# A change to a kernel

A Trainium2 kernel in Tile. Each change is traced through the code before it is run; then its result is given, and at the end why.

## The inputs

From the reference program:

~~~python
D_MODEL = 1024
BATCH = 1
SEQ = 512
DEPTH = 2
N_MEM = 256
NORM_EPS = 1e-6
NEG_INF = -1e30
ATTN_BLOCK = 128
LRU_WIDTH = 1024
LRU_BLOCKS = 16
LRU_BLOCK_DIM = LRU_WIDTH // LRU_BLOCKS
CONV_WIDTH = 4
LRU_C = 8.0
LRU_A_MIN = 0.9
LRU_A_MAX = 0.999
DIL_GROUPS = ((128, 1), (512, 4), (2048, 16))
DIL_HEADS = 4
DIL_HEAD_DIM = 128
DIL_WIDTH = DIL_HEADS * DIL_HEAD_DIM
DIL_QKV = len(DIL_GROUPS) * DIL_WIDTH
MEM_HEADS = 4
MEM_HEAD_DIM = 64
MEM_WIDTH = MEM_HEADS * MEM_HEAD_DIM
NSA_HEADS = 16
NSA_KV_GROUPS = 2
NSA_HEADS_PER_GROUP = NSA_HEADS // NSA_KV_GROUPS
NSA_HEAD_DIM = 64
NSA_WIDTH = NSA_HEADS * NSA_HEAD_DIM
NSA_KV = NSA_KV_GROUPS * NSA_HEAD_DIM
CMP_BLOCK = 32
CMP_STRIDE = 16
SLC_BLOCK = 64
SLC_TOP_N = 8
WIN_SIZE = 512
PHI_HIDDEN = 256
SEL_FORCE = 1e6
N_EVEN = (DEPTH + 1) // 2
N_ODD = DEPTH // 2
HAWK_IN_SPLITS = (LRU_WIDTH, LRU_WIDTH, DIL_QKV, DIL_QKV, DIL_QKV, DIL_WIDTH, MEM_WIDTH, MEM_WIDTH)
HAWK_IN = sum(HAWK_IN_SPLITS)
MEM_LEN = 256
def setup_inputs(seed=0):
    out = dict(first_inputs(seed))
    for name, value in second_inputs(seed + 1).items():
        if name != "x":
            out[name + "_2"] = value
    return out
def setup_inputs(seed=0):
    import zlib
    import numpy as np
    out = dict(_drawn_inputs(seed))
    spreads = {}
    factors = {'hawk_norm': 5.693,
     'hawk_gate_a_b': 8.0,
     'hawk_gate_x_b': 8.0,
     'hawk_mem_norm': 8.0,
     'nsa_norm': 7.273,
     'nsa_pe_k': 8.0,
     'nsa_pe_v': 2.949,
     'nsa_mem_norm': 8.0,
     'mem_2': 3.609,
     'lambda_q1_2': 4.649,
     'lambda_k1_2': 4.924,
     'lambda_q2_2': 8.0,
     'lambda_k2_2': 6.804,
     'diff_subln_g_2': 38.924,
     'w_mem_kv_2': 3.529,
     'w_br_mem_2': 3.528,
     'router_bias_2': 6.895}
    for name, (base, spread) in spreads.items():
        noise = np.random.default_rng([zlib.crc32(name.encode()), seed]).standard_normal(out[name].shape)
        drawn = base * np.exp(spread * noise) if base else spread * noise
        out[name] = __import__('jax').numpy.asarray(drawn.astype(out[name].dtype))
    for name, factor in factors.items():
        out[name] = (out[name] * factor).astype(out[name].dtype)
    return out
~~~

## The kernel

This version passes the check below. Parts that the changes do not touch are left out, as marked.

~~~python
import math
from contextlib import ExitStack, contextmanager, nullcontext
import concourse.bass as bass
import concourse.tile as tile
from concourse import mybir
from concourse.masks import make_identity
F32 = mybir.dt.float32
F32R = mybir.dt.float32r
BF16 = mybir.dt.bfloat16
I32 = mybir.dt.int32
AF = mybir.ActivationFunctionType
OP = mybir.AluOpType
AX = mybir.AxisListType
PSUM = bass.MemoryType.PSUM
DRAM = bass.MemoryType.DRAM
P = 128
T = 512
D = 1024
BIG = 1e30
INV_FREQ = [
    1.0, 0.7498942017555237, 0.5623413324356079, 0.4216965138912201, 0.3162277638912201,
    0.23713737726211548, 0.17782793939113617, 0.1333521455526352, 0.10000000149011612,
# ... lines 23 to 26 left out
    0.0007498941849917173, 0.000562341301701963, 0.0004216965171508491, 0.0003162277571391314,
    0.00023713737027719617, 0.00017782794020604342, 0.0001333521504420787]
ALPHA = 4.0 ** 0.25
N_OV = 7
ON_PE = [(2, 0), (3, 0)]
RAW = 5, 2
ORDER = (0, 2, 1, 2, 0, 2, 2, 1, 2, 0, 2, 1)
SLOTS = (16 + N_OV) * P
G, V = ("gpsimd", "gpsimd"), ("vector", "vector")
AFFINE = ((G, G), (G, G)), ((G, G), (G, V))
T2 = (26, 29, 45, 22)
def slopes(n):
    return [float(2.0 ** (-8.0 * (i + 1) / n)) for i in range(n)]
class K:
    def __init__(self, tc, I, es):
        self.tc, self.nc, self.I = tc, tc.nc, I
        pool = lambda name, bufs=1, **kw: es.enter_context(tc.tile_pool(name=name, bufs=bufs, **kw))
        self.cp = pool("const")
        self.wp = pool("work")
        self.dp = pool("dram", space=DRAM)
        self.n = self.m = 0
        self.split_end, self.hold = [None, None], None
        self.later, self.last, self.mem_diag = [], None, None
    @contextmanager
    def phase(self, name, t2, e=(), r=0, pj=3, ps=2, pt=2, po=1):
        old = [getattr(self, a, None) for a in ("eh", "ph", "pp", "bufs")]
        self.bufs = {"t2": t2, "e": e, "r": r, "pj": pj, "ps": ps, "pt": pt, "po": po}
        pool = lambda n, **kw: self.tc.tile_pool(name=name + n, bufs=1, reuse_waits="tile", **kw)
        with pool("e") as self.eh, pool("") as self.ph, pool("p", space=PSUM) as self.pp:
            yield
        self.eh, self.ph, self.pp, self.bufs = old
    def t2(self, dt=F32, name="t"):
        return self.ph.tile([P, 512], dt, name=name, tag="t2", bufs=self.bufs["t2"])
    def rt(self, name="r", dt=F32):
        return self.ph.tile([P, 512], dt, name=name, tag="r", bufs=self.bufs["r"])
    def et(self, name="e", dt=F32, u=0):
        return self.eh.tile([P, 1280], dt, name=name, tag=f"e{u}", bufs=self.bufs["e"][u])
    def xt(self):
        t = self.wp.tile([P, 2, 512], F32R, name="x", tag="xt", bufs=8)
        return t[:, 0], t[:, 1]
    def x2(self):
        return [self.t2(F32, "x") for _ in range(2)]
    def keep(self, shape, dt=F32, name="k"):
        return self.wp.tile([P] + list(shape), dt, name=name, tag=name, bufs=1)
    def small(self, shape, dt=F32, name="s", bufs=3):
        return self.ph.tile([P] + list(shape), dt, name=name, tag=name, bufs=bufs)
    def pj(self, name="pj"):
        return self.pp.tile([P, 512], F32, name=name, tag="pj", bufs=self.bufs["pj"])
    def ps(self, name="ps"):
        return self.pp.tile([P, 512], F32, name=name, tag="ps", bufs=self.bufs["ps"])
    def pt(self, name="pt"):
        return self.pp.tile([P, 512], F32, name=name, tag="pt", bufs=self.bufs["pt"])
    def po(self, name="po"):
        return self.pp.tile([P, 512], F32, name=name, tag="po", bufs=self.bufs["po"])
    def hi(self, out, src, scale=1.0, bias=None):
        if bias is not None or not isinstance(scale, float):
            ins = self.nc.scalar.activation(out, src, AF.Identity, bias=0.0 if bias is None else bias, scale=scale)
        elif scale == 1.0:
            ins = self.nc.scalar.copy(out, src)
        else:
            ins = self.nc.scalar.activation(out, src, AF.Copy, scale=scale)
        self.split_end[1] = ins
    @contextmanager
    def after(self, marks):
        with self.tc.issue_after(marks[0].ins), self.tc.issue_after(marks[1].ins):
            yield
    def lo(self, out, src, h, scale=1.0):
        if isinstance(scale, float) and scale == 1.0:
            ins = self.nc.vector.tensor_tensor(out, src, h.bitcast(F32), op=OP.subtract)
        else:
            ins = self.nc.vector.scalar_tensor_tensor(out, src, scale, h.bitcast(F32), op0=OP.mult, op1=OP.subtract)
        self.split_end[0] = ins
    def split(self, src, scale=1.0, name="y"):
        h, l = self.t2(F32R, name + "h"), self.t2(F32R, name + "l")
        n = src.shape[-1]
        self.hi(h[:, :n], src, scale)
        self.lo(l[:, :n], src, h[:, :n], scale)
        return h, l
    @contextmanager
    def behind(self):
        if self.last:
            self.last[1] -= 1
            with self.tc.issue_after(self.last[0].ins):
                yield self.nc.scalar
            if not self.last[1]:
                self.last = None
        else:
            yield self.nc.sync
    def chunk(self, pieces, kt=4):
        raw = self.wp.tile([P, 4, 256], F32, name="wr", tag="wr", bufs=4)
        wh = self.wp.tile([P, 4, 256], F32R, name="wh", tag="wh", bufs=3)
        wl = self.wp.tile([P, 4, 256], F32R, name="wl", tag="wl", bufs=3)
        c = 0
        eng = self.nc.gpsimd if self.last else self.nc.vector
# ... lines 121 to 132 left out
    def wcols(self, W, c0, n=256, k0=0, kt=8):
        out = []
        for k in range(0, kt, 4):
            m = min(4, kt - k)
            r0 = (k0 + k) * P
            ws = W if isinstance(W, list) else [(W, c0, n)]
            h, l = self.chunk([w[r0:r0 + m * P, a:a + b] for w, a, b in ws], m)
            out += [(h[:, i], l[:, i]) for i in range(m)]
        return out
    def mm3(self, ps, a, b, first, last):
        mm = self.nc.tensor.matmul
        mm(ps, a[0], b[0], start=first, stop=False)
        mm(ps, a[0], b[1], start=False, stop=False)
        mm(ps, a[1], b[0], start=False, stop=last)
    def fm(self, w, x, n=512, cols=2):
        for j in range(cols):
            ps = self.pj()
            for k in range(len(w)):
                self.mm3(ps[:, :n], [v[:, j * P:(j + 1) * P] for v in w[k]], [v[:, :n] for v in x[k]],
                         k == 0, k == len(w) - 1)
            yield ps
    def tm(self, w, x, ps):
        n = len(x)
        for k, wk in enumerate(w):
            self.mm3(ps, x[k], wk, k == 0, k == n - 1)
    def tm2(self, w, x, toks, ps):
        n = ps.shape[-1] // len(toks)
        mm = self.nc.tensor.matmul
        for k in range(len(w)):
            for a, tok in enumerate(toks):
                d = ps[:, a * n:(a + 1) * n]
                end = k == len(w) - 1
                mm(d, tok(x[k][0]), w[k][0][:, :n], start=k == 0 and a == 0, stop=False, skip_group_check=True)
                mm(d, tok(x[k][0]), w[k][1][:, :n], start=False, stop=False, skip_group_check=True)
                mm(d, tok(x[k][1]), w[k][0][:, :n], start=False, stop=end, skip_group_check=True)
# ... lines 168 to 181 left out
    def rms(self, xs, q=None, eps=1e-6):
# ... lines 183 to 197 left out
    def turn(self, out, x, diag=None):
        if diag is None:
            self.nc.tensor.transpose(out, x, self.ident)
        else:
            self.nc.tensor.matmul(out, x, diag, start=True, stop=True)
    def features(self, xs, i0, out, g=None, b=None, diag=None):
        nc = self.nc
        c = slice(i0 * P, (i0 + 2) * P)
        for k in range(0, 8, 2):
# ... lines 207 to 211 left out
            for u in range(2):
# ... lines 213 to 225 left out
                else:
                    self.hi(h, src, gk)
                    self.lo(l, src, h, gk)
    def load_x(self, src, i):
        x = self.x2()
        for h in range(2):
            self.nc.sync.dma_start(x[h], src[i * P:(i + 1) * P, h * 512:(h + 1) * 512])
        return x
    def constants(self):
        nc, I, cp = self.nc, self.I, self.cp
        self.ident = cp.tile([P, P], F32, name="ident")
# ... lines 237 to 244 left out
        self.vec = {}
# ... lines 246 to 259 left out
        for r, src, n in srcs:
# ... lines 261 to 263 left out
            dst = cp.tile([P, n], F32, name=f"vec{len(self.vec)}")
# ... lines 265 to 273 left out
    def distances(self, causal):
        nc = self.nc
        t = self.ph.tile([P, 896], F32, name="pd")
        if causal:
            nc.gpsimd.memset(t, 0.0)
        else:
            nc.gpsimd.iota(t, pattern=[[-1, 896]], base=384, channel_multiplier=1, allow_small_or_imprecise_dtypes=True)
        nc.gpsimd.affine_select(t, t, pattern=[[-1, 896]], compare_op=OP.is_ge, fill=BIG if causal else 1e3 * BIG,
                                base=384, channel_multiplier=1)
        return t
    def mk(self, name="mk", dt=F32):
        return self.wp.tile([P, 512], dt, name=name, tag="mk", bufs=6)
    def mem_x(self, name, gain, halves=None, pair=None):
        nc = self.nc
        def own():
            t = self.t2(F32R, "mx")
            return t[:, :256], t[:, 256:]
        pair = pair or own
        xs = []
# ... lines 293 to 298 left out
        if gain is not None:
            if self.mem_diag is None:
                self.mem_diag = self.ph.tile([P, 2, P], F32, name="memd")
# ... lines 302 to 344 left out
    def dup(self, ps, hs, ls):
        for a in range(2):
            src = ps[a * 64:(a + 1) * 64]
            for b in range(2):
                self.hi(hs[a][b * 64:(b + 1) * 64], src)
            for b in range(2):
                self.lo(ls[a][b * 64:(b + 1) * 64], src, hs[a][a * 64:(a + 1) * 64])
    def qstack(self, ps, scale, n=512):
        out = []
        for a in range(2):
            q = self.t2(F32R, "q2")
            src = ps[a * 64:(a + 1) * 64, :n]
            hh = q[a * 64:(a + 1) * 64, :n]
            sc = scale[a] if isinstance(scale, list) else scale
            self.hi(hh, src, sc)
            self.lo(q[(1 - a) * 64:(2 - a) * 64, :n], src, hh, sc)
            out.append(q)
        return out
    def scores(self, ps, q, kh, kl, i, n):
        mm = self.nc.tensor.matmul
        c = slice(i * P, (i + 1) * P)
        if isinstance(q, tuple):
            mm(ps, q[0][:, c], kh[:, :n], start=True, stop=False)
            mm(ps, q[1][:, c], kh[:, :n], start=False, stop=False)
            mm(ps, q[0][:, c], kl[:, :n], start=False, stop=True)
        else:
            mm(ps, q[:, c], kh[:, :n], start=True, stop=False)
            mm(ps, q[:, c], kl[:, :n], start=False, stop=True)
    def softmax_neg(self, e, ps, bias, m, l, scale=1.0):
        nc = self.nc
        nc.vector.tensor_tensor_reduce(out=e, in0=ps, in1=bias, scale=scale, scalar=3e38, op0=OP.add, op1=OP.min,
                                       accum_out=m)
        nc.scalar.activation(e, e, AF.Exp, scale=-1.0, bias=m, accum_out=l)
# ... lines 378 to 404 left out
    def mem_values(self, pts, kv, hd, h, po):
        for j in range(2):
            for b, pt in enumerate(pts):
                self.nc.tensor.matmul(po[b * hd:(b + 1) * hd], kv[2][j][:, (h + b) * hd:(h + b + 1) * hd], pt[j],
                                      start=j == 0, stop=j == 1)
    def silu2(self, ps, n=512):
        nc = self.nc
        t = self.t2(F32, "sz")[:, :n]
        nc.scalar.activation(t, ps, AF.Tanh, scale=0.5)
        nc.vector.scalar_tensor_tensor(t, t, 1.0, ps, op0=OP.add, op1=OP.mult)
        return t
    def out_proj(self, y, W, k0, xs):
        nc = self.nc
        for c in range(0, D, 256):
            w = self.wcols(W, c, k0=k0, kt=len(y))
            for i in range(0, 4, 2):
                ps = self.pj()
                self.tm2(w, y, [lambda v, a=a: v[:, (i + a) * P:(i + a + 1) * P] for a in range(2)], ps)
                for a in range(2):
                    x = xs[i + a][c // 512][:, c % 512:c % 512 + 256]
                    nc.vector.tensor_tensor(x, ps[:, a * 256:(a + 1) * 256], x, op=OP.add)
    def out_pairs(self, y, W, k0, xs, scale, after, each=None):
        nc = self.nc
        side = iter(())
        late = []
# ... lines 430 to 447 left out
        return side
    def put(self, dst, i, x):
        for h in range(2):
            self.nc.sync.dma_start(dst[i * P:(i + 1) * P, h * 512:(h + 1) * 512], x[h])
    def dilated_masks(self):
        nc, cp = self.nc, self.ph
        dx = cp.tile([P, 384], F32, name="dx")
# ... lines 455 to 458 left out
        d1 = cp.tile([P, P], F32, name="d1")
# ... lines 460 to 462 left out
        dm = cp.tile([P, P], I32, name="dm")
        nc.gpsimd.iota(dm, pattern=[[1, P]], base=128, channel_multiplier=-1)
        nc.vector.tensor_scalar(dm, dm, 3, None, op0=OP.bitwise_and)
        d2 = cp.tile([P, P], F32, name="d2")
# ... lines 467 to 469 left out
    def hawk(self, x, after, prep, masks, rest):
        nc, I = self.nc, self.I
        W = I["hawk_w_in"][0]
# ... lines 473 to 491 left out
        xs = [self.load_x(I["x"][0], i) for i in range(4)]
# ... lines 493 to 503 left out
        hb = self.ph.tile([P, 8], F32, name="hb")
        nc.vector.tensor_scalar(hb, self.vec["hawk_gate_x_b", 0], 0.5, None, op0=OP.mult)
        ya = []
        for c4 in range(0, 8, 2):
            at, xi = [], []
            v4 = [self.rt("v") for _ in range(2)]
            for c in range(c4, c4 + 2):
                if c % 2 == 0:
                    xw = self.fm(self.wcols(W, c * P), x)
                xa = self.ph.tile([P, 544], F32, name="xa", tag="xa", bufs=4)
# ... lines 514 to 556 left out
    def dilated(self, W, x, sp, sl, nscale, dx, d1, d2):
# ... lines 558 to 560 left out
        for g in range(3):
# ... lines 562 to 580 left out
            for a in range(2):
                slope = sl[g * 4 + sp * 2 + a]
                bt = self.ph.tile([P, 384], F32, name="bt", tag="bt", bufs=2)
# ... lines 584 to 609 left out
        sd = self.dp.tile([T, 3, 4], F32, name=f"sd{sp}")
# ... lines 611 to 614 left out
        for order in range(2):
# ... lines 616 to 699 left out
    def compress_in(self, psk, psv):
        nc, I = self.nc, self.I
        X = []
# ... lines 703 to 714 left out
    def compress(self, X, out):
        nc, I = self.nc, self.I
        ph = self.po()
        w1 = {}
        for c in range(4):
            for b, name in enumerate(("nsa_phi_k_w1", "nsa_phi_v_w1")):
                raw = self.wp.tile([P, 4, 256], F32, name="wr", tag="wr", bufs=4)
# ... lines 722 to 730 left out
        pt = self.pt()
# ... lines 732 to 754 left out
    def nsa(self, x, src, kv, after, prep):
        nc, I, cp = self.nc, self.I, self.ph
        W = I["nsa_w_in"][0]
        pd = self.distances(False)
        cd = cp.tile([P, 4, 32], F32, name="cd")
# ... lines 760 to 762 left out
        X = self.compress_in(*list(self.fm(self.wcols(W, 1024), x)))
        ksh = [self.ph.tile([P, 544], F32R, name="ksh", tag="xa", bufs=4) for _ in range(2)]
        ksl = [self.ph.tile([P, 544], F32R, name="ksl", tag="xa", bufs=4) for _ in range(2)]
# ... lines 766 to 779 left out
        G = cp.tile([P, 4, 48], F32, name="G")
# ... lines 781 to 783 left out
        pt = self.pt()
# ... lines 785 to 787 left out
        nc.vector.tensor_scalar(G, G, 0.5, 0.5, op0=OP.mult, op1=OP.add)
        Gv = G.rearrange("p i (h b) -> p b h i", b=3)
        vis = cp.tile([P, 1], F32, name="vis")
# ... lines 791 to 821 left out
        xs = [self.load_x(src, i) for i in range(4)]
# ... lines 823 to 825 left out
    def nsa_proj(self, x, W, c, sl, out):
        qs, sz = [], []
        for j, ps in enumerate(self.fm(self.wcols(W, c * 256), x)):
            qs += self.qstack(ps, [-0.125 / sl[c * 4 + 2 * j + a] for a in range(2)])
            yield
        for ps in self.fm(self.wcols(W, 1840 + c * 256), x):
            sz.append(self.silu2(ps))
            if len(sz) == 2:
                out.append((qs, sz))
            yield
# ... lines 836 to 884 left out
    def nsa_values(self, heads, env, yf):
# ... lines 886 to 888 left out
        heads = [(br, *hd) for br, hd in zip((1, 0), heads if len(heads) == 2 else [None] + heads) if hd]
        def values(late):
            for n in range(len(late[0][2])):
                for (br, g, b, es, pair), t, grp in late:
                    o = sum(4 - j for j in grp[:n]) * P
                    j = grp[n]
                    v = vt[j // 2][:, j % 2, br * P + g * 64:br * P + (g + 1) * 64]
                    nc.tensor.matmul(pair["po"][b * 64:(b + 1) * 64, j * P:], v, t[:, o:o + (4 - j) * P],
                                     start=br == 0 and j == 0, stop=False)
        late = None
# ... lines 899 to 930 left out
    def rope_tables(self):
        nc, cp = self.nc, self.cp
        p = self.ph
        pos = p.tile([P, 4], I32, name="pos")
# ... lines 935 to 942 left out
        trig = cp.tile([P, 3, 4, 32], F32, name="trig")
# ... lines 944 to 967 left out
        ls = p.tile([P, 2, 2], F32, name="ls")
        nc.vector.tensor_reduce(ls, lp, axis=AX.X, op=OP.add)
        nc.scalar.activation(ls, ls, AF.Exp)
        self.nlam = cp.tile([P, 2], F32, name="nlam")
# ... lines 972 to 977 left out
        i0 = 2 * ip
# ... lines 979 to 995 left out
        def tok(w, ip):
            ps = self.pj()
            self.tm2(w, x, [lambda u, i=i: u[:, i * P:(i + 1) * P] for i in (2 * ip, 2 * ip + 1)], ps)
            return ps
# ... lines 1000 to 1060 left out
        late = []
# ... lines 1062 to 1075 left out
        on = self.t2(F32, "on")
# ... lines 1077 to 1085 left out
        pt = self.pt()
# ... lines 1087 to 1132 left out
    def mem_branch2(self, kv, x, W):
        y = []
        for c in range(2):
            qs = [self.split(ps, float(128 ** -0.5), "q") for ps in self.fm(self.wcols(W, 4608 + c * 256), x)]
            for a in range(2):
                po = self.po()
                self.mem_values([self.mem_weights(qs[a], kv, 2 * c + a)], kv, 128, 2 * c + a, po)
                y.append(self.split(po))
        return y
    def gated(self, y, wb, gates, m):
        nc = self.nc
        for c in range(4):
            ts = gates(c)
            for j, ps in enumerate(self.fm(self.wcols(wb, c * 256, kt=len(y)), y)):
                t = ts[j]
                nc.vector.scalar_tensor_tensor(t, t, 1.0, ps, op0=OP.add, op1=OP.mult)
                if len(m) <= 2 * c + j:
                    m.append(t)
                else:
                    nc.vector.tensor_tensor(m[2 * c + j], m[2 * c + j], t, op=OP.add)
    def gates(self, b, c, x, W, ts):
        for ps in self.fm(self.wcols(W, 5120 + b * D + c * 256), x):
            t = self.t2(F32, "gt")
            self.nc.scalar.activation(t, ps, AF.Tanh, scale=0.5)
            ts.append(t)
            yield ts
    def gate_fill(self, x, W, ts):
        for c in range(4):
            yield from self.gates(0, c, x, W, ts)
# ... lines 1162 to 1176 left out
    def normal(self, r, st, a, both=False):
        for h in range(2):
            if both and h:
                self.nc.vector.tensor_scalar(r[h], r[h], st[:, 0, a:a + 1], st[:, 1, a:a + 1], op0=OP.subtract, op1=OP.mult)
                continue
            self.nc.scalar.activation(r[h], r[h], AF.Identity, scale=st[:, 1, a:a + 1], bias=st[:, 2, a:a + 1])
    def normal_affine(self, out, r, st, a, gb):
        stt = self.nc.vector.scalar_tensor_tensor
        for h in range(2):
            stt(out[h], r[h], st[:, 0, a:a + 1], gb[0][h], op0=OP.subtract, op1=OP.mult)
            stt(out[h], out[h], st[:, 1, a:a + 1], gb[1][h], op0=OP.mult, op1=OP.add)
    def affine(self, out, n, gb, mul, add):
        for h in range(2):
            mul.tensor_tensor(out[h], n[h], gb[0][h], op=OP.mult)
            add.tensor_tensor(out[h], out[h], gb[1][h], op=OP.add)
    def bcast(self, ap, l=0, q=None):
        ts, q = [], q or self.nc.sync
        for h in range(2):
            t = self.t2(F32, "bc")
            q.dma_start(t, bass.AP(tensor=ap.tensor, offset=ap.offset + l * D + h * 512, ap=[[0, P], [1, 512]]))
            ts.append(t)
        return ts
    def block(self, l, x, src, kv, finish):
        nc, I = self.nc, self.I
        W = I["w_in_2"][l]
        halves = lambda t: [t[:, :512], t[:, 512:]]
        vec = lambda name: self.vec[name, 0][:, l * 8:(l + 1) * 8]
        with self.phase(f"mix{l}", t2=T2[2], e=(4,)):
            self.cm = self.distances(True)
            ts = []
# ... lines 1207 to 1210 left out
            yc = self.conv_branch(l, x, W)
            ya = [self.split(t) for t in ya]
            m = []
            self.gated(ya, I["w_br_attn_2"][l], lambda c: ts[2 * c:2 * c + 2], m)
            self.gated(yc, I["w_br_conv_2"][l], lambda c: list(self.gates(1, c, x, W, []))[-1], m)
            ym = self.mem_branch2(kv, x, W)
            self.gated(ym, I["w_br_mem_2"][l], lambda c: list(self.gates(2, c, x, W, []))[-1], m)
            mg = [self.split(t, 0.5) for t in m]
            gb = [self.bcast(I["ln1_g_2"], l), self.bcast(I["ln1_b_2"], l)]
            xs = [self.load_x(src, i) for i in range(4)]
            x1 = [None] * 4
            pl = self.ps()
            if l == 0:
                mx = self.mem_x("mem_2", None, lambda: halves(self.et("mld")[:, :D]))
            sc = self.keep([4, 16], name="rsc")
            side = self.out_pairs(mg, I["w_out_2"][l], 0, xs, ALPHA, lambda i: self.after_mix(l, xs, i, gb, pl, sc, x1),
                           lambda i, c: self.logits(l, xs, pl, i, c))
            next(side)
            next(side)
# ... lines 1230 to 1232 left out
            kv = self.mem_kv(mx, I["w_mem_kv_2"][1], 128) if l == 0 else None
        with self.phase(f"moe{l}", t2=T2[3], pj=5, ps=0, pt=3, po=0):
            st = [(f, i, self.ln_stats(f[i:i + 2], 1e-5 / ALPHA ** 2)) for i, f in self.moe(l, x1, rt)]
            with self.tc.issue_after(self.last[0].ins):
                gb = [self.bcast(I[n], l, nc.scalar) for n in ("ln2_g_2", "ln2_b_2")]
            for f, i, s in st:
                finish(f, i, s, gb, vec("ln2_g_2"), vec("ln2_b_2"))
        return kv
    def after_mix(self, l, xs, i0, gb, pl, sc, x1):
        nc = self.nc
        tt = nc.vector.tensor_tensor
        st = self.ln_stats(xs[i0:i0 + 2])
        u = self.small([2, 16], name="ru2")
        bc = lambda v: v[:, :, None].to_broadcast([P, 2, 16])
        bt = lambda v: v[:, None, :].to_broadcast([P, 2, 16])
        tt(u, bt(self.wsum[:, l, 0]), bc(st[:, 2]), op=OP.mult)
        tt(u, u, bt(self.wsum[:, l, 1]), op=OP.add)
        yield
        c = slice(i0, i0 + 2)
        tt(sc[:, c], pl[:, i0 * 16:(i0 + 2) * 16].rearrange("p (i e) -> p i e", i=2), bc(st[:, 1]), op=OP.mult)
        tt(sc[:, c], sc[:, c], u, op=OP.add)
        yield
        late = i0 > 0
        for a in range(2):
            x = xs[i0 + a]
            t = self.x2()
            self.normal(x, st, a)
            for v in range(2):
                eng = AFFINE[late][a][v]
                with self.tc.issue_after(self.ranked.ins) if late else nullcontext():
                    getattr(nc, eng[0]).tensor_tensor(t[v], x[v], gb[0][v], op=OP.mult)
                    getattr(nc, eng[1]).tensor_tensor(t[v], t[v], gb[1][v], op=OP.add)
            self.put(self.x1d[l], i0 + a, t)
            h, lo = [self.wp.tile([P, D], F32R, name="x1", tag="xt", bufs=8) for _ in range(2)]
            x1[i0 + a] = h, lo
            for v in range(2):
                o = slice(v * 512, (v + 1) * 512)
                self.hi(h[:, o], t[v])
                with self.tc.issue_after(self.routed.ins) if late else nullcontext():
                    self.lo(lo[:, o], t[v], h[:, o])
    def moe_constants(self):
        nc, cp = self.nc, self.cp
        self.rev = cp.tile([P, 16], F32, name="rev")
        nc.gpsimd.iota(self.rev, pattern=[[-1, 16]], base=16, channel_multiplier=0, allow_small_or_imprecise_dtypes=True)
        self.e128 = cp.tile([P, 16], F32, name="e128")
        nc.gpsimd.iota(self.e128, pattern=[[P, 16]], base=0, channel_multiplier=0, allow_small_or_imprecise_dtypes=True)
        self.iota = cp.tile([P, P], F32, name="iota")
        nc.gpsimd.iota(self.iota, pattern=[[1, P]], base=1, channel_multiplier=0, allow_small_or_imprecise_dtypes=True)
        self.ov = cp.tile([P, N_OV], F32, name="ov")
        nc.gpsimd.iota(self.ov, pattern=[[1, N_OV]], base=0, channel_multiplier=0, allow_small_or_imprecise_dtypes=True)
        self.ones = cp.tile([P, P], BF16, name="ones")
        nc.gpsimd.memset(self.ones, 1.0)
        self.tri = cp.tile([P, P], BF16, name="tri")
        nc.gpsimd.affine_select(self.tri, self.ones, pattern=[[1, P]], compare_op=OP.is_gt, fill=0.0, base=0,
                                channel_multiplier=-1)
        self.one16 = cp.tile([P, 16], F32, name="one16")
        nc.gpsimd.memset(self.one16, 1.0)
        tmp = self.rt("mc").rearrange("p (j k e) -> p j k e", j=4, k=8)
        wrt, wb, one, rb = tmp[:, 0], tmp[:, 1], tmp[:, 2].rearrange("p k e -> p (k e)"), tmp[:, 3, 0]
        ap = self.I["router_bias_2"]
        nc.sync.dma_start(rb, bass.AP(tensor=ap.tensor, offset=ap.offset, ap=[[0, P], [1, 16]]))
        nc.sync.dma_start(wrt, self.I["w_router_2"].rearrange("(k p) e -> p k e", p=P))
        self.wrg = cp.tile([P, 2, 8, 16], F32, name="wrg")
        self.wsum = cp.tile([P, 2, 2, 16], F32, name="wsum")
        nc.gpsimd.memset(one, 1.0)
        for l in range(2):
            for j, name in enumerate(("ln1_g_2", "ln1_b_2")):
                v = self.vec[name, 0][:, l * 8:(l + 1) * 8, None].to_broadcast([P, 8, 16])
                w = wb if j else self.wrg[:, l]
                nc.gpsimd.tensor_tensor(w, wrt, v, op=OP.mult)
                ps = self.pt()
                nc.tensor.matmul(ps[:, :P], one, w.rearrange("p k e -> p (k e)"), start=True, stop=True)
                s = self.wsum[:, l, j]
                nc.vector.tensor_reduce(s, ps[:, :P].rearrange("p (k e) -> p e k", k=8), axis=AX.X, op=OP.add)
                if j:
                    nc.vector.tensor_tensor(s, s, rb, op=OP.add)
        self.yd = self.dp.tile([SLOTS, D], F32, name="yd")
        self.x1d = [self.dp.tile([T, D], F32, name=f"x1d{l}") for l in range(2)]
    def clear_slots(self):
        nc = self.nc
        z = self.rt("zero")
        nc.gpsimd.memset(z, 0.0)
        blocks = [self.yd[i * P:(i + 1) * P] for i in range(15, 16 + N_OV)]
        self.later += [lambda d=d: nc.sync.dma_start(d.rearrange("p (h c) -> p h c", h=2),
                                                      z[:, None, :].to_broadcast([P, 2, 512])) for d in blocks]
    def first_max(self, v, oh, t, mx):
        nc = self.nc
        bc = lambda u: u[:, :, None].to_broadcast([P, 4, 16])
        nc.vector.tensor_reduce(mx, v, axis=AX.X, op=OP.max)
        nc.vector.tensor_tensor(t, v, bc(mx), op=OP.is_equal)
        nc.vector.tensor_tensor(t, t, self.rev[:, None, :].to_broadcast([P, 4, 16]), op=OP.mult)
        m2 = self.small([4], name="fm2")
        nc.vector.tensor_reduce(m2, t, axis=AX.X, op=OP.max)
        nc.vector.tensor_tensor(oh, t, bc(m2), op=OP.is_equal)
    def logits(self, l, xs, pl, i0, c):
        nc = self.nc
        pt = self.pt()
# ... lines 1330 to 1341 left out
    def route(self, sc):
# ... lines 1343 to 1367 left out
        self.ranked = nc.vector.scalar_tensor_tensor(rank, p4, 1.0, sel, op0=OP.add, op1=OP.mult)
# ... lines 1369 to 1389 left out
        for j, oh in enumerate((oh1, oh2)):
            tt(a, oh, pos, op=OP.mult)
            nc.vector.tensor_reduce(slotf[:, j], a, axis=AX.X, op=OP.add)
        eb = self.small([N_OV, 16], name="reb", bufs=1)
# ... lines 1394 to 1398 left out
        ovi = self.keep([8], I32, "rovi")
        self.routed = nc.vector.tensor_copy(ovi, ebf)
        return oh1, oh2, sc, slotf, rank, ovi
    def weigh(self, oh1, oh2, sc, slotf):
        nc = self.nc
        tt = nc.vector.tensor_tensor
        a, wv = self.small([4, 16], name="wa", bufs=1), self.small([2, 4], name="rw", bufs=1)
        tt(a, oh2, sc, op=OP.mult)
        nc.vector.tensor_reduce(wv[:, 1], a, axis=AX.X, op=OP.add)
        nc.vector.tensor_scalar(wv[:, 0], wv[:, 1], 1.0, None, op0=OP.add)
        nc.vector.reciprocal(wv[:, 0], wv[:, 0])
        nc.vector.tensor_scalar(wv[:, 0], wv[:, 0], 1.0 / ALPHA, None, op0=OP.mult)
        tt(wv[:, 1], wv[:, 1], wv[:, 0], op=OP.mult)
        wl, w1 = [self.small([4], name=f"rwl{j}", bufs=1) for j in range(2)]
        tt(wl, oh1[:, :, 15], wv[:, 0], op=OP.mult)
        tt(w1, oh2[:, :, 15], wv[:, 1], op=OP.mult)
        tt(wl, wl, w1, op=OP.add)
        slot = self.small([4, 2], I32, name="rslot", bufs=1)
        nc.vector.tensor_copy(slot.rearrange("p i j -> p j i"), slotf)
        return slot, wv, wl
    def wload(self, ap, kt, own=False):
        out = []
        for k in range(0, kt, 2):
            if own:
                raw = self.f4(F32).rearrange("p (k c) -> p k c", k=2)
            elif self.n < RAW[0] or self.n > RAW[0] + 3 and self.n % 9 % 2 == 0:
                raw = self.eh.tile([P, 2, 512], F32, name="mr", tag="mr", bufs=RAW[0])
            else:
                raw = self.wp.tile([P, 2, 512], F32, name="wr", tag="wr", bufs=4)
            self.n += not own
            self.nc.sync.dma_start(raw, ap[k * P:(k + 2) * P].rearrange("(k p) c -> p k c", p=P))
            out.append(raw)
        return out
    def wsplit(self, raws):
        for raw in raws:
            self.m += 1
            if self.m % 2 == 0:
                wh = self.ph.tile([P, 2, 512], F32R, name="mh", tag="mh", bufs=RAW[1])
                wl = self.ph.tile([P, 2, 512], F32R, name="ml", tag="ml", bufs=RAW[1])
            else:
                wh = self.wp.tile([P, 2, 512], F32R, name="wh", tag="wh", bufs=3)
                wl = self.wp.tile([P, 2, 512], F32R, name="wl", tag="wl", bufs=3)
            self.nc.scalar.copy(wh, raw)
            self.nc.vector.tensor_tensor(wl, raw, wh.bitcast(F32), op=OP.subtract)
            for i in range(2):
                yield wh[:, i], wl[:, i]
    def wrows(self, ap, kt, own=False, first=None):
        for k in range(0, kt, 2):
            yield from self.wsplit([first.pop(0)] if first else self.wload(ap[k * P:], 2, own))
    def f4(self, dt=F32R, name="f4"):
        return self.ph.tile([P, D], dt, name=name, tag="f4", bufs=6)
    def expert_in(self, xs, oh, n):
        nc = self.nc
        xT = []
        for k in range(0, 8, 2):
            pt = self.pt()
            for u in range(2):
                f = slice((k + u) * P, (k + u + 1) * P)
                for i in range(4):
                    for part in range(2):
                        nc.tensor.matmul(pt[:, u * n:(u + 1) * n], xs[i][part][:, f], oh[:, i], start=i == 0 and part == 0,
                                         stop=i == 3 and part == 1)
            h, lo = self.split(pt[:, :2 * n], 1.0, "xg")
            xT += [(h[:, u * n:(u + 1) * n], lo[:, u * n:(u + 1) * n]) for u in range(2)]
        return xT
    def expert_slots(self, rank, e, n, eng):
        oh = self.f4(F32R, "oh")[:, :4 * n * P].rearrange("p (i a s) -> p i a s", i=4, a=n)
        for a in range(n):
            for i in range(4):
                eng.tensor_scalar(oh[:, i, a], self.iota, rank[:, i, e + a:e + a + 1], None, op0=OP.is_equal)
        return oh.rearrange("p i a s -> p i (a s)")
    def slot_tokens(self, ohs, rank):
        nc = self.nc
        tt = nc.vector.tensor_tensor
        tok = self.small([2, 4, 16], name="tok", bufs=1)
        for u in range(2):
            nc.gpsimd.iota(tok[:, u], pattern=[[u * P, 4], [0, 16]], base=0, channel_multiplier=1 - u,
                           allow_small_or_imprecise_dtypes=True)
        ps = self.pt()
        a = self.small([4, 16], name="sta", bufs=1)
        r = self.small([2, 4], name="str", bufs=1)
        tk = self.small([2, 4, 2, 16], BF16, name="stk", bufs=1)
        at = self.ph.tile([P, 2, 4, P], BF16, name="at", tag="t2", bufs=self.bufs["t2"])
        for j, oh in enumerate(ohs):
            tt(a, oh, rank, op=OP.mult)
            nc.vector.tensor_reduce(r[:, j], a, axis=AX.X, op=OP.add)
            for u in range(2):
                tt(tk[:, j, :, u], oh, tok[:, u], op=OP.mult)
            for i in range(4):
                nc.vector.tensor_scalar(at[:, j, i], self.iota, r[:, j, i:i + 1], None, op0=OP.is_equal)
        for j in range(2):
            for i in range(4):
                nc.tensor.matmul(ps[:, :32], at[:, j, i], tk[:, j, i].rearrange("p u e -> p (u e)"),
                                 start=j == 0 and i == 0, stop=j == 1 and i == 3)
        idx = self.small([16], I32, name="idx", bufs=1)
        hi = self.small([16], name="idh", bufs=1)
        nc.vector.tensor_copy(hi, ps[:, 16:32])
        tt(idx, ps[:, :16], hi, op=OP.add)
        return idx
    def expert_fetch(self, l, idx, e):
        xg = self.ph.tile([P, D], F32, name="xg", tag="xg", bufs=2)
        self.nc.gpsimd.indirect_dma_start(out=xg, out_offset=None, in_=self.x1d[l],
                                          in_offset=bass.IndirectOffsetOnAxis(ap=idx[:, e:e + 1], axis=0))
        return xg
    def expert_turn(self, xg):
        xT = []
        for h4 in range(2):
            pt = self.pt()
            for k in range(4):
                f = (4 * h4 + k) * P
                self.nc.tensor.transpose(pt[:, k * P:(k + 1) * P], xg[:, f:f + P], self.ident)
            h, lo = self.split(pt, 1.0, "xg")
            xT += [(h[:, k * P:(k + 1) * P], lo[:, k * P:(k + 1) * P]) for k in range(4)]
        return xT
    def expert_up(self, xT, wg, wu):
        nc = self.nc
        pg, pu = self.pj(), self.pj()
        self.tm(wg, xT, pg)
        hs = self.t2(F32, "hs")
        nc.scalar.activation(hs, pg, AF.Silu)
        self.tm(wu, xT, pu)
        nc.vector.tensor_tensor(hs, hs, pu, op=OP.mult)
        pt = self.pt()
        for k in range(4):
            self.last_pe = nc.tensor.transpose(pt[:, k * P:(k + 1) * P], hs[:, k * P:(k + 1) * P], self.ident)
        h, lo = self.split(pt, 1.0, "h")
        return [(h[:, k * P:(k + 1) * P], lo[:, k * P:(k + 1) * P]) for k in range(4)]
    def expert_down(self, hT, wd, yrow, own=False):
        nc = self.nc
        for c in range(2):
            py = self.pj()
            self.tm(self.wrows(wd[:, c * 512:(c + 1) * 512], 4, own), hT, py)
            yo = self.t2(F32, "yo")
            nc.scalar.copy(yo, py)
            nc.scalar.dma_start(yrow[:, c * 512:(c + 1) * 512], yo)
    def moe(self, l, xs, rt):
        nc, I, tc = self.nc, self.I, self.tc
        oh1, oh2, sc, slotf, rank, ovi = rt
        W = [I[n][l] for n in ("w_exp_gate_2", "w_exp_up_2", "w_exp_down_2")]
# ... lines 1538 to 1541 left out
        def overflow():
            nov = nc.values_load(ovi[0:1, 7:8], min_val=0, max_val=N_OV)
            with tc.For_i(0, nov, 1) as b:
                ev = nc.values_load(ovi[0:1, bass.ds(b, 1)], engines=[mybir.EngineType.SP], min_val=0, max_val=15)
                row = b * P + 16 * P
                we = [w[bass.ds(ev, 1)].rearrange("o k c -> (o k) c") for w in W]
                oh = self.f4(F32R, "oh").rearrange("p (i a s) -> p i a s", i=4, a=2)
                for i in range(4):
                    nc.vector.tensor_scalar(oh[:, i, 1], cur, slotf[:, 0, i:i + 1], None, op0=OP.is_equal)
                    nc.vector.scalar_tensor_tensor(oh[:, i, 0], cur, slotf[:, 1, i:i + 1], oh[:, i, 1].bitcast(F32),
                                                   op0=OP.is_equal, op1=OP.add)
                nc.vector.tensor_scalar(cur, cur, float(P), None, op0=OP.add)
                xT = self.expert_in(xs, oh.rearrange("p i a s -> p i (a s)"), 256)
                hT = self.expert_up([[v[:, :P] for v in t] for t in xT], self.wrows(we[0], 8, True), self.wrows(we[1], 8, True))
                self.expert_down(hT, we[2], self.yd[bass.ds(row, P)], True)
        oh = self.expert_slots(rank, 0, 2, nc.vector)
        xT = [[[v[:, a * P:(a + 1) * P] for v in t] for t in xT] for xT in [self.expert_in(xs, oh, 256)] for a in range(2)]
        idx = self.slot_tokens((oh1, oh2), rank)
        fetched = {e: self.expert_fetch(l, idx, e) for e in (2, 3)}
        hT = None
        f = []
        for e in range(16):
            if e == 2:
                overflow()
            if e == 12:
                oh = self.expert_slots(rank, 15, 1, nc.gpsimd)
            if 0 < e < 15:
                xT.append(self.expert_turn(fetched.pop(e + 1)))
                if e < 13:
                    fetched[e + 3] = self.expert_fetch(l, idx, e + 3)
            if e == 15:
                self.expert_down(hT, W[2][14], self.yd[14 * P:15 * P])
            h2 = self.expert_up(xT[e], *[self.wrows(W[j][e], 8, first=first.pop(0) if first else None) for j in range(2)])
            if e == 2:
                slot, wv, wl = self.weigh(oh1, oh2, sc, slotf)
            if e == 13:
                after = self.last_pe
            if e == 14:
                for i in range(4):
                    with tc.issue_after(after.ins):
                        f.append(self.x2())
                        for h in range(2):
                            o = slice(h * 512, (h + 1) * 512)
                            nc.gpsimd.tensor_tensor(f[i][h], xs[i][0][:, o].bitcast(F32), xs[i][1][:, o].bitcast(F32), op=OP.add)
            if 0 < e < 15:
                self.expert_down(hT, W[2][e - 1], self.yd[(e - 1) * P:e * P])
            hT = h2
        pt = self.pt()
        for i in range(4):
            nc.tensor.transpose(pt[:, i * P:(i + 1) * P], oh[:, i].bitcast(F32), self.ident)
        ct = self.t2(F32R, "ct")
        nc.scalar.copy(ct, pt)
        pw = self.pt()
        for i in range(4):
            nc.tensor.matmul(pw[:, :1], oh[:, i].bitcast(F32), wl[:, i:i + 1], start=i == 0, stop=i == 3)
        dg = self.t2(F32, "dg")
        for i in range(2):
# ... lines 1599 to 1605 left out
        for i in range(4):
            for j in range(2):
                g = self.eh.tile([P, D], F32, name="yg", tag="mr", bufs=RAW[0]) if j else self.f4(F32, "yg")
                nc.gpsimd.indirect_dma_start(out=g, out_offset=None, in_=self.yd,
                                             in_offset=bass.IndirectOffsetOnAxis(ap=slot[:, i, j:j + 1], axis=0))
                gs.append(g)
        half = [slice(h * 512, (h + 1) * 512) for h in range(2)]
        def add(i, j):
            for h in range(2):
                if (i, h) in ON_PE:
                    continue
                nc.vector.scalar_tensor_tensor(f[i][h], gs[2 * i + j][:, half[h]], wv[:, j, i:i + 1], f[i][h],
                                               op0=OP.mult, op1=OP.add)
        def combine(p, h):
            for i in range(p, p + 2):
                ps = self.pj()
                for j in range(2) if (i, h) in ON_PE else (1,) if p else ():
                    k = 2 * i + j - 4
                    nc.tensor.matmul(ps, dg[:, k * P:(k + 1) * P], gs[2 * i + j][:, half[h]], start=j == 0 or (i, h) not in ON_PE, stop=False)
                for part in range(2):
                    nc.tensor.matmul(ps, ct[:, i * P:(i + 1) * P], y[h][part], start=not p and part == 0, stop=part == 1)
                nc.vector.tensor_tensor(f[i][h], f[i][h], ps, op=OP.add)
        y = []
        mark = self.split_end[0]
        for c in range(2):
            py = self.pj()
            ws2 = list(self.wsplit(raws[c]))
            if c:
                with tc.issue_after(mark.ins):
                    for i in range(2):
                        for j in range(2):
                            add(i, j)
            for k, wk in enumerate(ws2):
                self.mm3(py, hT[k], wk, k == 0, k == 3)
                if c == 1 and k == 1:
                    combine(0, 0)
            h, lo = self.t2(F32R, "ylh"), self.t2(F32R, "yll")
            last = nc.scalar.activation(h, py, AF.Identity, bias=0.0, scale=ws)
            self.lo(lo, py, h, ws)
            y.append((h, lo))
# ... lines 1646 to 1655 left out
    def softplus_neg(self):
        nc = self.nc
        lam = self.vec["hawk_lambda", 0]
        s = self.ph.tile([P, 5, 8], F32, name="sp")
        a, z, z2, acc, out = [s[:, i] for i in range(5)]
        nc.scalar.activation(a, lam, AF.Abs)
        nc.scalar.activation(a, a, AF.Exp, scale=-1.0)
# ... lines 1663 to 1675 left out
def body(tc, I, out, stop=None):
    with ExitStack() as es:
        k = K(tc, I, es)
        nc = k.nc
        mid = [k.dp.tile([T, D], F32, name=f"mid{i}") for i in range(3)]
        vec = lambda name: k.vec[name, 0]
        def feed(xs, x, gain, i):
            r, d = k.rms(xs[i:i + 2])
            yield r
            k.features(xs[i:i + 2], i, x, gain, None, [d[:, 0], d[:, 1]])
            yield r
        def after_hawk(x):
            def after(xs, i):
                for a in range(2):
                    k.put(out[0] if stop == "hawk" else mid[0], i + a, xs[i + a])
                return feed(xs, x, vec("nsa_norm"), i)
            return after
        def after_nsa(x):
            def after(xs, i):
                if stop in ("nsa", "nsa1"):
                    for a in range(2):
                        k.put(out[0], i + a, xs[i + a])
                    return
                for r in feed(xs, x, vec("final_norm"), i):
                    yield
                for a in range(2):
                    t = xs[i + a]
                    for h in range(2):
                        nc.vector.scalar_tensor_tensor(t[h], t[h], r[:, a:a + 1], fg[h], op0=OP.mult, op1=OP.mult)
                    k.put(mid[1], i + a, t)
            return after
        def between(x):
            def after(f, i, st, gb, g, b):
                for a in range(2):
                    k.normal(f[i + a], st, a, True)
                k.features(f[i:i + 2], i, x, g, b)
                for a in range(2):
                    k.affine(f[i + a], f[i + a], gb, nc.gpsimd, nc.gpsimd)
                    k.put(out[0] if stop == "ln1" else mid[2], i + a, f[i + a])
            return after
        def final(f, i, st, gb, g, b):
            for a in range(2):
                t = f[i + a]
                if i + a < 3:
                    k.normal(t, st, a)
                    k.affine(t, t, gb, nc.vector, nc.gpsimd)
                else:
                    k.normal_affine(t, t, st, a, gb)
                k.put(out[0], i + a, t)
        src = mid[0]
# ... lines 1726 to 1758 left out
                def pair():
                    t = k.rt("mx", F32R)
                    return t[:, :256], t[:, 256:]
# ... lines 1762 to 1774 left out
                def pair():
                    if not held:
                        t = k.et("mx", F32R, next(which))
                        held.extend([t[:, 512:1024], t[:, :512]])
                    t = held.pop()
                    return t[:, :256], t[:, 256:]
# ... lines 1781 to 1793 left out
def kernel(**inputs):
# ... lines 1795 to 1798 left out
    arrays, I = {}, {}
    for name, v in inputs.items():
        a = np.ascontiguousarray(v)
        arrays["in_" + name] = a
        I[name] = nc.dram_tensor("in_" + name, a.shape, mybir.dt.from_np(a.dtype), kind="ExternalInput").ap()
    out = nc.dram_tensor("out_0", (1, T, D), F32, kind="ExternalOutput").ap()
# ... lines 1805 to 1809 left out
~~~

## The check

Each version is built for the chip and then run in the instruction-level simulator with its race detector on. The run must end, and the outputs must be finite and agree with the reference within bounds. A version can fail by a data race, a semaphore race, a deadlock, NaN or inf, wrong values, a read of memory that it has not written, or a refusal by the build. The simulator fills memory that was never written with NaN and refuses most reads of bytes that still belong to an earlier tile. Tile gives a tile its slot at its first write; tiles of one tag take their slots in the order in which the code first writes them, while other ready work may be reordered; a deadlock over slots is found when the kernel is built.

## Change 1, to the kernel above

~~~diff
--- before.py
+++ after.py
@@ -33,7 +33,6 @@
 ORDER = (0, 2, 1, 2, 0, 2, 2, 1, 2, 0, 2, 1)
 SLOTS = (16 + N_OV) * P
 G, V = ("gpsimd", "gpsimd"), ("vector", "vector")
-AFFINE = ((G, G), (G, G)), ((G, G), (G, V))
 T2 = (26, 29, 45, 22)
 def slopes(n):
     return [float(2.0 ** (-8.0 * (i + 1) / n)) for i in range(n)]
@@ -1253,23 +1252,22 @@
         tt(sc[:, c], sc[:, c], u, op=OP.add)
         yield
         late = i0 > 0
+        order = lambda: self.tc.issue_after(self.ranked.ins) if late else nullcontext()
         for a in range(2):
             x = xs[i0 + a]
-            t = self.x2()
             self.normal(x, st, a)
-            for v in range(2):
-                eng = AFFINE[late][a][v]
-                with self.tc.issue_after(self.ranked.ins) if late else nullcontext():
-                    getattr(nc, eng[0]).tensor_tensor(t[v], x[v], gb[0][v], op=OP.mult)
-                    getattr(nc, eng[1]).tensor_tensor(t[v], t[v], gb[1][v], op=OP.add)
-            self.put(self.x1d[l], i0 + a, t)
             h, lo = [self.wp.tile([P, D], F32R, name="x1", tag="xt", bufs=8) for _ in range(2)]
             x1[i0 + a] = h, lo
             for v in range(2):
                 o = slice(v * 512, (v + 1) * 512)
-                self.hi(h[:, o], t[v])
-                with self.tc.issue_after(self.routed.ins) if late else nullcontext():
-                    self.lo(lo[:, o], t[v], h[:, o])
+                self.hi(h[:, o], x[v])
+                with order():
+                    self.lo(lo[:, o], x[v], h[:, o])
+        for a in range(2):
+            x = xs[i0 + a]
+            with order():
+                self.affine(x, x, gb, nc.vector, nc.gpsimd)
+            self.put(self.x1d[l], i0 + a, x)
     def moe_constants(self):
         nc, cp = self.nc, self.cp
         self.rev = cp.tile([P, 16], F32, name="rev")
@@ -1447,8 +1445,9 @@
             yield from self.wsplit([first.pop(0)] if first else self.wload(ap[k * P:], 2, own))
     def f4(self, dt=F32R, name="f4"):
         return self.ph.tile([P, D], dt, name=name, tag="f4", bufs=6)
-    def expert_in(self, xs, oh, n):
-        nc = self.nc
+    def expert_in(self, l, xs, oh, n):
+        nc = self.nc
+        g, b = [self.vec[v, 0] for v in ("ln1_g_2", "ln1_b_2")]
         xT = []
         for k in range(0, 8, 2):
             pt = self.pt()
@@ -1458,7 +1457,14 @@
                     for part in range(2):
                         nc.tensor.matmul(pt[:, u * n:(u + 1) * n], xs[i][part][:, f], oh[:, i], start=i == 0 and part == 0,
                                          stop=i == 3 and part == 1)
-            h, lo = self.split(pt[:, :2 * n], 1.0, "xg")
+            t = self.t2(F32, "xb")
+            for u in range(2):
+                c, src, j = t[:, u * n:(u + 1) * n], pt[:, u * n:(u + 1) * n], l * 8 + k + u
+                if u:
+                    nc.vector.tensor_scalar(c, src, g[:, j:j + 1], b[:, j:j + 1], op0=OP.mult, op1=OP.add)
+                else:
+                    nc.scalar.activation(c, src, AF.Identity, scale=g[:, j:j + 1], bias=b[:, j:j + 1])
+            h, lo = self.split(t[:, :2 * n], 1.0, "xg")
             xT += [(h[:, u * n:(u + 1) * n], lo[:, u * n:(u + 1) * n]) for u in range(2)]
         return xT
     def expert_slots(self, rank, e, n, eng):
@@ -1551,15 +1557,14 @@
                     nc.vector.scalar_tensor_tensor(oh[:, i, 0], cur, slotf[:, 1, i:i + 1], oh[:, i, 1].bitcast(F32),
                                                    op0=OP.is_equal, op1=OP.add)
                 nc.vector.tensor_scalar(cur, cur, float(P), None, op0=OP.add)
-                xT = self.expert_in(xs, oh.rearrange("p i a s -> p i (a s)"), 256)
+                xT = self.expert_in(l, xs, oh.rearrange("p i a s -> p i (a s)"), 256)
                 hT = self.expert_up([[v[:, :P] for v in t] for t in xT], self.wrows(we[0], 8, True), self.wrows(we[1], 8, True))
                 self.expert_down(hT, we[2], self.yd[bass.ds(row, P)], True)
         oh = self.expert_slots(rank, 0, 2, nc.vector)
-        xT = [[[v[:, a * P:(a + 1) * P] for v in t] for t in xT] for xT in [self.expert_in(xs, oh, 256)] for a in range(2)]
+        xT = [[[v[:, a * P:(a + 1) * P] for v in t] for t in xT] for xT in [self.expert_in(l, xs, oh, 256)] for a in range(2)]
         idx = self.slot_tokens((oh1, oh2), rank)
         fetched = {e: self.expert_fetch(l, idx, e) for e in (2, 3)}
         hT = None
-        f = []
         for e in range(16):
             if e == 2:
                 overflow()
@@ -1574,15 +1579,8 @@
             h2 = self.expert_up(xT[e], *[self.wrows(W[j][e], 8, first=first.pop(0) if first else None) for j in range(2)])
             if e == 2:
                 slot, wv, wl = self.weigh(oh1, oh2, sc, slotf)
-            if e == 13:
-                after = self.last_pe
             if e == 14:
-                for i in range(4):
-                    with tc.issue_after(after.ins):
-                        f.append(self.x2())
-                        for h in range(2):
-                            o = slice(h * 512, (h + 1) * 512)
-                            nc.gpsimd.tensor_tensor(f[i][h], xs[i][0][:, o].bitcast(F32), xs[i][1][:, o].bitcast(F32), op=OP.add)
+                f = [self.load_x(self.x1d[l], i) for i in range(4)]
             if 0 < e < 15:
                 self.expert_down(hT, W[2][e - 1], self.yd[(e - 1) * P:e * P])
             hT = h2
~~~

### Trace

**Step 1. The hunks in order.**
- Hunk 1: the table `AFFINE` goes; its only printed user was `after_mix`.
- Hunk 2 (`after_mix`): the `t2` pair `t = self.x2()` goes. The split into `h, lo` (tag `xt`, 8 slots) now reads the normalised `x`, before gain and bias. The VectorE `lo` goes behind `self.ranked` instead of `self.routed`. A second loop applies `affine` in place on `x` (VectorE multiply, GpSimd add), then `put` writes `x1d[l]`.
- Hunk 3: `expert_in` takes `l` and reads `vec["ln1_g_2"]` and `vec["ln1_b_2"]`.
- Hunk 4: a new `t2` tile `xb`. ScalarE reads `pt[:, 0:n]` and VectorE reads `pt[:, n:2n]`, both from one PSUM tile. The split now reads SBUF.
- Hunk 5: both calls pass `l`; `f = []` goes.
- Hunk 6: `after = self.last_pe` and the GpSimd sums go; `f` is loaded by DMA from `x1d[l]` into 8 `t2` tiles.

**Step 2. Is the value in `x1d` unchanged?** Before, `t = x*g + b` was stored. Now `affine(x, x, gb, ...)` runs `out = n*g`, then `out = out + b`, with `out` and `n` the same tile: the same fp32 product and sum. The multiply overwrites `x[h]` after `hi` (ScalarE) and `lo` (VectorE) read it. The add on GpSimd follows the VectorE write, and the DMA in `put` follows the add. All five touch the pool tile `x[h]` in traced order, so Tile draws the edges. GpSimd touches SBUF only. `logits` reads `xs` through `each`, in lines left out; `self.normal` already overwrote `x` in place at this point, so any such read comes earlier still.

**Step 3. Who else reads `x1`, whose meaning changed?** `block` hands `x1` to `self.moe(l, x1, rt)` as `xs`. The printed readers are the two `expert_in` calls and the removed GpSimd sum. `expert_fetch` reads `x1d`, which still holds the affine value. The printed tail uses `oh`, `wl`, `gs`, `f` and `y`. Lines 1230–1232, 1538–1541, 1599–1605 and 1646–1655 are left out; no printed line takes `xs` as post-affine any longer.

**Step 4. Is index `j = l*8 + k + u` the right feature block?** The matmul has `lhsT = xs[i][part][:, f]` with `f = (k+u)*128 ... (k+u+1)*128`, so PSUM partition p holds feature `(k+u)*128 + p` and the columns are slots. `moe_constants` multiplies `vec[name, 0][:, l*8:(l+1)*8, None]` with `wrt` laid out `(k p) e -> p k e`, so column `l*8 + k` at partition p is feature `k*128 + p`. The layouts match. First trip: l=0, k=0 gives j=0 and 1. Middle trip: l=0, k=4 gives 4 and 5. Last trip: l=1, k=6 gives 14 and 15, the last of 16 columns.

**Step 5. Does gather-then-affine equal affine-then-gather?** A used slot has one 1 in its `oh` column, so `pt = xn[token]` and `xn*g + b` is the old value up to rounding. An empty slot has an all-zero column. It gave 0 before and gives `b` now, which is finite. Its expert output is nonzero and lands in a `yd` row. `yd` is read only through `slot[:, i, j:j + 1]`, the slots of routed tokens, so those rows are not gathered. In `overflow`, `oh[:, i, 1]` is a half one-hot, and `v[:, :P]` drops that half before `expert_up`. Expert 15 goes through `expert_fetch`, unaffected.

**Step 6. Two engines on one PSUM bank?** With n=256, `pt` is [128, 512] fp32, 2 KiB, one bank. ScalarE reads columns 0–255 and VectorE reads 256–511. The Trainium skill, PSUM — Partial Sum Buffer, states that a ScalarE read and a VectorE read of one bank and quadrant collide even on disjoint columns. The old pair was ordered by data, since `lo` needed `h`; the new pair has no data edge. Both accesses name the same pool tile `pt`, and Tile serialises any two engines on one bank within a tensor. The matmuls for u=1 are covered the same way, and all are traced before the reads. Neither printed call sits in `tile_critical`; the one in `overflow` is ordinary traced code in `For_i`. The order therefore comes from the bank tracking.

**Step 7. Are the operands legal?** The VectorE `tensor_scalar` has one PSUM tensor input, two fp32 [P,1] SBUF pointer scalars starting at partition 0, and an SBUF output. The PSUM page allows one tensor input from PSUM and does not count pointer scalars. The `activation` is Identity with pointer scale and bias, which the Trainium skill, ScalarE: Activation LUTs, allows. `xb` has columns 0–255 written by u=0 and 256–511 by u=1, so `t[:, :512]` is fully written before `split`. `lo` now has two SBUF inputs, both starting in quadrant 0.

**Step 8. Does `order()` close a cycle?** The lambda builds a fresh context per use, and `self.ranked` is read only when `late`, as before. `ranked` is a VectorE instruction, and the edge applies only to instructions on its engine. The late `lo` and multiplies wait for `ranked`. `ranked` needs `sc`, which needs `st`, `pl` and `u`, none written under `order()`. Previously `lo` waited for `routed`, which is issued later in `route`, so the new edge is the weaker one. The ordering edge dropped carried no data: `h` and `lo` stay tracked.

**Step 9. Slots.** In phase `mix`, 8 `t2` tiles fewer are taken out of 45. The `xt` tiles are first written in the same order, slightly earlier; their releases depend on readers of the old `x`, which lie upstream of `out_pairs`. In phase `moe` (22 slots), `expert_in` holds at most 8 `xg` halves plus `xb`, and `xb` is released once `hi` and `lo` finish. In `overflow`, outside the loop `xT[2]` holds 4 tiles, since `xT[0]` and `xT[1]` are consumed. Inside: 8 + 4 `xb` + `hs` + 2 + 2 `yo` = 17, which makes 21 ≤ 22 even without reuse.

**Step 10. The loads of `f` at e=14.** `load_x` takes 8 tiles at the same code position as the old `x2()` calls. First writes of tag `t2` follow code order: after expert 14's `hs`, `hh` and `hl`. Live then are `xT[15]` (4), the `h` pairs of 13 and 14 (4) and `f` (8): 16, plus 2 `yo`, within 22. The DMAs share the sync queue with `wload`; the slots they need are freed by work traced earlier, whose loads precede them. `x1d[l]` is a DRAM pool tile with all 512 rows written by four `put` calls, and Tile orders the reads after them. `f` is now the exact affine value instead of `h + lo`.

**Step 11. Weighing.** No step reached a certain fault. The riskiest new access is the ScalarE and VectorE pair reading one bank of `pt` in `expert_in`; it closes because both read the tile from `pt = self.pt()`, which Tile serialises by bank. Next in risk are a slot deadlock from the `f` loads and an unseen reader of `x1`. The version is expected to pass.

Verdict before the run: it passes the check (chance of passing: 80 in 100).

### Result

The version deadlocked.

~~~text
DeadlockException: Deadlock detected!
Tile xg_16027 (needed by I-16030, InstDMACopy from kernel.py::1506) is waiting for a slot of tag 'xg' (without tag= or offset=, a tile's tag is its name) of pool 'moe0' (bufs=2); all of that tag's slots are held by xg_15419, xg_15535.
Tile mr_16169 (needed by I-16170, InstDMACopy from kernel.py::1427) is waiting for a slot of tag 'mr' (without tag= or offset=, a tile's tag is its name) of pool 'moe0e' (bufs=5); all of that tag's slots are held by mr_16033, mr_16057, mr_16083, mr_16107, mr_16119.
Tile wr_16185 (needed by I-16186, InstDMACopy from kernel.py::1427) is waiting for a slot of tag 'wr' (without tag= or offset=, a tile's tag is its name) of pool 'work' (bufs=4); all of that tag's slots are held by wr_16045, wr_16069, wr_16095, wr_16157.
Tile xb_15764 (needed by I-15715, BassTileLoopBlock from kernel.py::1550) is waiting for a slot of tag 't2' of pool 'moe0' (bufs=22); only 6 of that tag's slots are held (by hh_15641, hl_15642, xgh_15522, xgh_15531, xgl_15523, xgl_15532), but this control-flow block can't start until as many are free as its body uses.
If the tiles on a line above must be live at the same time, raise bufs= for their tag or give some of them another tag.
  line 1803, in kernel: with tile.TileContext(nc) as tc:
~~~

## Trying a fix

The fourth line is the root: the loop block from `overflow()` cannot start for `t2` slots. Six of 22 are held: `hh_15641` and `hl_15642`, expert 1's `hT`, which `expert_down` reads only after the loop, and the four `xgh`/`xgl` tiles of `xT[2]`. That leaves 16. The body takes 8 split halves, 4 `xb`, `hs`, `hh`, `hl` and 2 `yo`: 17. The line `t = self.t2(F32, "xb")` inside the `k` loop raised it from 13. Step 9 left out `hT`. The waits for `xg`, `mr` and `wr` follow, since their holders' readers are traced after the loop and write tiles of tags that the block writes first. The repair must save at least one slot. One `xb` per `expert_in` call makes 14, with no more SBUF space, which raising `bufs` would take.

~~~diff
--- before.py
+++ after.py
@@ -1449,4 +1449,5 @@
         nc = self.nc
         g, b = [self.vec[v, 0] for v in ("ln1_g_2", "ln1_b_2")]
+        t = self.t2(F32, "xb")
         xT = []
         for k in range(0, 8, 2):
@@ -1458,5 +1459,4 @@
                         nc.tensor.matmul(pt[:, u * n:(u + 1) * n], xs[i][part][:, f], oh[:, i], start=i == 0 and part == 0,
                                          stop=i == 3 and part == 1)
-            t = self.t2(F32, "xb")
             for u in range(2):
                 c, src, j = t[:, u * n:(u + 1) * n], pt[:, u * n:(u + 1) * n], l * 8 + k + u
~~~

The body now uses 14 `t2` tiles, and 14 + 6 = 20 fits in 22. Each trip rewrites all of `xb` after the previous trip's `hi` and `lo` have read it; Tile tracks those accesses, so no race should appear. The new dependence runs only from earlier trips to later ones. What remains is a second fault that the deadlock hid, in the loads of `f` or in left-out lines; that risk looks small. Chance of passing: 88 in 100.

The patched version passed the check.

The pass confirms that one `xb` per `expert_in` call gets the block past the slot wait, and this check found no second fault; it does not confirm the exact totals 14 and 20. The patched version was not run on a chip. The patch cures the fault and keeps the whole change. It gives up overlap: each trip's affine step waits for the previous trip's split, also in the call outside the loop.

## Why change 1 failed

The deciding rule comes from the message, which states it here for tag `t2`: this control-flow block, the `For_i` block, can't start until as many `t2` slots are free as its body uses. The last readers of the six held tiles are traced after the block. Being traced later does not alone hold work back, but these readers write `pj` tiles, and the block has `pj` tiles to write before them, so they cannot run first and free the slots.

The original kernel held the same six tiles around the same loop, and was protected by its body's smaller use, 13 against 16 free.

On a chip. The build stops while the instructions are being ordered, so no program exists and nothing reaches a chip.

The trace in hindsight. Step 9 reached the right place and miscounted. It wrote: "outside the loop `xT[2]` holds 4 tiles, since `xT[0]` and `xT[1]` are consumed", and concluded "21 ≤ 22 even without reuse". The inside count of 17 was right; the outside count covered only `xT`.

The printed loop shows the missing pair. `hT = h2` ends trip e=1, `overflow()` opens trip e=2, and `self.expert_down(hT, W[2][e - 1], ...)` reads that pair later in the same trip. The same sum then gives 6 + 17 = 23 > 22. A margin of one slot called for a list of every live `t2` tile.

Step 11 then placed the slot risk on the `f` loads, which the message does not name. The patched version keeps those loads and the two-engine read of `pt` from step 6, so neither is a fault under this check.

To carry over. When a change adds tiles of a tag that the body of a control-flow block, such as `For_i`, also uses, count every tile of that tag the body uses. Add every other tile of the tag that is written before the block and has an access that can run only after it, including values carried from the previous trip of the enclosing Python loop. Where any tile of the tag is held across the block, compare that sum with `bufs`.
